# A change to a kernel

A Trainium2 kernel in raw Bass. Each change is traced through the code before it is run; then its result is given, and at the end why.

## The inputs

From the reference program:

~~~python
D_MODEL = 1024
BATCH = 1
SEQ = 256
DEPTH = 1
GLA_HEADS = 4
GLA_DK = 128
GLA_DV = 256
GLA_RANK = 16
GLA_TAU = 16.0
GLA_CHUNK = 64
MOBA_HEADS = 8
MOBA_DH = 64
MOBA_BLOCK = 256
MOBA_TOPK = 3
MOBA_Q_CHUNK = 16
REL_BUCKETS = 32
REL_MAX_DIST = 128
D_FF = 2816
CONV_W = 3
EPS = 1e-6
N_BRANCHES = 2
NEG_INF = -1e30
GLA_QK_W = GLA_HEADS * GLA_DK
GLA_V_W = GLA_HEADS * GLA_DV
MOBA_W = MOBA_HEADS * MOBA_DH
IN_SPLITS = (GLA_QK_W, GLA_QK_W, GLA_V_W, GLA_V_W, GLA_RANK, MOBA_W, MOBA_W, MOBA_W, N_BRANCHES * D_MODEL)
D_IN = 2 * GLA_QK_W + 2 * GLA_V_W + GLA_RANK + 3 * MOBA_W + N_BRANCHES * D_MODEL
D_MIX = D_MODEL
SB_HEADS = 8
SB_HEAD_DIM = 64
SB_WIDTH = SB_HEADS * SB_HEAD_DIM
POOL_WINDOWS = (2, 4, 8, 16)
POOL_GROUPS = len(POOL_WINDOWS)
POOL_WIDTH = D_MIX - SB_WIDTH
POOL_GROUP_DIM = POOL_WIDTH // POOL_GROUPS
IN_PROJ_COLS = 3 * SB_WIDTH + POOL_WIDTH
Q_BLOCK = 128
N_MEM = 256
MEM_HEADS = 4
MEM_HEAD_DIM = D_MODEL // MEM_HEADS
N_EXPERTS = 32
TOP_K = 4
def setup_inputs(seed=0):
    out = dict(first_inputs(seed))
    for name, value in second_inputs(seed + 1).items():
        if name != "x":
            out[name + "_2"] = value
    for name, value in third_inputs(seed + 2).items():
        if name != "x":
            out[name + "_3"] = value
    return out
def setup_inputs(seed=0):
    import zlib
    import numpy as np
    out = dict(_drawn_inputs(seed))
    spreads = {}
    factors = {'g_mem_q_2': 3.033,
     'b_expert_in_2': 5.637,
     'b_expert_out_2': 5.234,
     'l0_ffn1_norm_3': 3.948,
     'l0_a_q_norm_3': 8.0,
     'l0_a_k_norm_3': 8.0,
     'l0_idx_k_norm_3': 4.017,
     'l0_b_q_norm_3': 6.838,
     'l0_b_k_norm_3': 7.09,
     'l0_b_lq1_3': 3.402,
     'l0_b_lk1_3': 4.471,
     'l0_b_subln_3': 5.632,
     'l0_mem_norm_3': 8.0,
     'l0_mem_src_norm_3': 8.0,
     'l0_mem_q_norm_3': 8.0,
     'l0_mem_k_norm_3': 8.0,
     'l0_ffn2_norm_3': 7.668,
     'l1_ffn1_norm_3': 8.0,
     'l1_mix_norm_3': 8.0,
     'l1_c_q_norm_3': 8.0,
     'l1_c_k_norm_3': 8.0,
     'l1_c_rel_bias_3': 2.872,
     'l1_mem_norm_3': 8.0,
     'l1_mem_src_norm_3': 8.0,
     'l1_mem_q_norm_3': 8.0,
     'l1_mem_k_norm_3': 8.0,
     'l1_ffn2_norm_3': 28.255}
    for name, (base, spread) in spreads.items():
        noise = np.random.default_rng([zlib.crc32(name.encode()), seed]).standard_normal(out[name].shape)
        drawn = base * np.exp(spread * noise) if base else spread * noise
        out[name] = jnp.asarray(drawn.astype(out[name].dtype))
    for name, factor in factors.items():
        out[name] = (out[name] * factor).astype(out[name].dtype)
    return out
~~~

## The kernel

This version passes the check below. Parts that the changes do not touch are left out, as marked.

~~~python
import math
from contextlib import ExitStack
import numpy as np
import concourse.bass as bass
from concourse import mybir
F32 = mybir.dt.float32
ALU = mybir.AluOpType
ACT = mybir.ActivationFunctionType
AX_X = mybir.AxisListType.X
P = 128
T = 256
D = 1024
KT = D // P
CH = 4096
SLOTS = 5
# ... lines 16 to 19 left out
E = 32
LOT = 64
# ... lines 22 to 28 left out
    at, out = 0, {}
# ... lines 30 to 77 left out
    first = np.arange(16)
# ... lines 79 to 99 left out
def columns(w):
    n = w.shape[1] // 512
    return w.reshape(KT, P, n, 512).transpose(2, 1, 0, 3).reshape(n, P, CH)
# ... lines 103 to 112 left out
def stream_of(a):
# ... lines 114 to 129 left out
    for l in ("l0", "l1"):
        g = lambda n: f(f"{l}_{n}_3")
        out += [up_pairs(g("ffn1_wg"), g("ffn1_wu")), rows_22(g("ffn1_wd"))]
        w = g("w_in")
# ... lines 134 to 140 stand in the diff
        out += [w[::-1] if l == "l0" else w, columns(g("mem_wq")), rows(g("mem_wo"))]
        out += [up_pairs(g("ffn2_wg"), g("ffn2_wu")), rows_22(g("ffn2_wd"))]
    out += [by_head(half) for l in ("l0", "l1") for half in np.split(f(f"{l}_mem_wkv_3"), 2, 1)]
# ... lines 144 to 180 left out
class Banks:
    def __init__(self, filled, emptied):
        self.filled, self.emptied = filled, emptied
        self.fills, self.of = [0] * 8, {}
    def begin(self, pe, key, bank):
        n = self.fills[bank]
        if n:
            pe.wait_ge(self.emptied[bank], n)
        self.fills[bank] += 1
        self.of[key] = (bank, n)
        return bank
    def skip(self, bank, times):
        self.fills[bank] += times
    def wait_filled(self, eng, key):
        bank, n = self.of[key]
        eng.wait_ge(self.filled[bank], n + 1)
        return bank
    def wait_emptied(self, eng, key):
        bank, n = self.of[key]
        eng.wait_ge(self.emptied[bank], n + 1)
def build(nc, stream, small_d, const_d, onehot_d, x_d, mem2_d, mem3_d, b_down_d, tables_d, out_d):
    n_chunks = stream.shape[0] - 4
    with ExitStack() as ctx:
        def sb(name, cols, parts=P):
            return ctx.enter_context(nc.sbuf_tensor(f"sb_{name}", [parts, cols], F32))
        WEIGHTS = sb("weights", SLOTS * CH + 2 * 1024 + KT * T)
        WEIGHT_PLACES = (0, 1, 4, 2, 3)
        W = [WEIGHTS[:, s * CH:(s + 1) * CH] for s in WEIGHT_PLACES]
        EX, TR, O = (WEIGHTS[:, SLOTS * CH + a:SLOTS * CH + b] for a, b in ((0, 1024), (1024, 2048), (2048, 4096)))
        X, H, SQ = sb("x", KT * T), sb("h", KT * T), sb("squares", KT * T)
        Q, K, R = sb("q", KT * T), sb("k", KT * T), sb("r", KT * T)
        V = sb("v", 3072)
        A = sb("a", 8192)
        W.append(A[:, 0:CH])
        A_SLOT = SLOTS
        RSTD, RSTD_X, BOTH_GAINS = sb("rstd", T + 2), sb("rstd_x", T), sb("both_gains", 19)
# ... lines 217 to 219 left out
        PS = [ctx.enter_context(nc.psum_tensor(f"ps{b}", [P, 512], F32)) for b in range(8)]
        sems = {}
        def sem(name):
            if name not in sems:
                sems[name] = ctx.enter_context(nc.semaphore(name))
            return sems[name]
        banks = Banks([sem(f"bank{b}_filled") for b in range(8)], [sem(f"bank{b}_emptied") for b in range(8)])
        loaded = [sem(f"slot{s}_loaded") for s in range(SLOTS + 1)]
# ... lines 228 to 232 left out
        def rows_sem(n, j):
            return sem(f"rows{n}_{j}_loaded")
        def S(name, a=0, b=None):
# ... lines 236 to 240 left out
        def tile(buf, i, n=1):
            return buf[:, i * T:(i + n) * T]
        def tiles(buf, n, first=0):
# ... lines 244 to 246 left out
        FACTOR, TOKEN_FACTOR = RSTD[:, 0:T], [RSTD[:, T + t:T + t + 1] for t in range(2)]
        SOURCE2 = A[:, 22 * T:30 * T]
        MEMORY_WEIGHTS = small[:, SMALL["w_pool"][0]:SMALL["w_lr_up"][1]]
# ... lines 250 to 253 left out
        HOMES = [WEIGHTS[:, 2 * CH:4 * CH], WEIGHTS[:, 0:2 * CH], A[:, :], WEIGHTS[:, 4 * CH:6 * CH]]
        MOE_HOMES = len(HOMES)
        EXPERT_ROW = 2 * CH
        by_pairs = bass.AP(tensor=stream.tensor, offset=0, ap=[[P * EXPERT_ROW, 6 * E // 2], [EXPERT_ROW, P], [1, EXPERT_ROW]])
        by_experts = bass.AP(tensor=stream.tensor, offset=0, ap=[[CH, 6 * E * P - 2 * P + 2], [EXPERT_ROW, P], [1, CH]])
# ... lines 259 to 264 stand in the diff
            return lambda i: S(name, i if each else 0, (i if each else 0) + 1)
# ... lines 266 to 317 left out
        def half(buf, first, h, lo=0, n=T):
# ... lines 319 to 345 left out
        def keys(causal, t):
# ... lines 347 to 352 left out
        GLA = dict(EP=A[:, 4096:5120], EN=A[:, 5120:6144], KE=A[:, 6144:7168], KTOK=A[:, 7168:8192],
# ... lines 354 to 366 left out
        def stick(h, kind):
            at = (4 * (h % 2) + kind) * 512
# ... lines 369 to 376 left out
        PAIR = 2 * LOT
# ... lines 378 to 393 left out
        class Lots:
# ... lines 395 to 398 left out
            def sem(self, name):
                return sem(f"{self.tag}_{name}")
            def fill(self, i, bank, k):
                return i * self.fills[bank] + (self.base[bank] + k + (self.memory if bank == 1 else 0))
            def wait_filled(self, eng, i, fill):
                eng.wait_ge(self.filled[fill[0]], self.fill(i, *fill) + 1)
            def wait_emptied(self, eng, i, fill):
                eng.wait_ge(self.emptied[fill[0]], self.fill(i, *fill) + 1)
        first_lots = Lots("expert", banks.filled, banks.emptied, [0] * 4, 1, [sem(f"home{i}_loaded") for i in range(MOE_HOMES)], 1,
                          released)
        more_lots = Lots("more", [sem(f"more_bank{b}_filled") for b in range(4)],
                         [sem(f"more_bank{b}_emptied") for b in range(4)], [1] * 4, 0,
                         [sem(f"more_home{i}_loaded") for i in range(MOE_HOMES)], 2, sem("more_chunks_released"))
# ... lines 412 to 416 left out
        IDX_W_T = tile(R, 6)
        SCORE, LEFT, LAM = A[:, 6144:6656], A[:, 6656:7168], R[:, 5 * T:5 * T + 128]
        COMBINED = [(Q[:, 0:1024], Q[:, 1024:2048], K[:, 0:1024]), (K[:, 1024:2048], O[:, 0:1024], O[:, 1024:2048])]
        TOKEN_SUMS, KEPT = [V[:, i * 512:(i + 1) * 512] for i in range(4)], [V[:, (8 + i) * T:(9 + i) * T] for i in range(4)]
        PROJECTED = {"b1": [("ka", 0), ("va", 0), ("va", 1), ("qb", 0), ("kb", 0), ("vb", 0), ("ra", 0), ("ra", 1)],
                     "b2": [("u2", 0), ("k2", 0), ("v2", 0)]}
        BY_TOKEN = {"va": lambda t: V[:, t * 1536:t * 1536 + 1024], "vb": lambda t: V[:, t * 1536 + 1024:(t + 1) * 1536],
                    "v2": lambda t: V[:, 2048 + t * 512:2560 + t * 512]}
# ... lines 425 to 432 stand in the diff
        FOUR_SPARE = {"b1": spare, "b2": spare, "l0": four, "l1": four}
        SUMS_AT = {"b1": W[PRE_SLOTS + 1][:, 0:2048], "b2": W[PRE_SLOTS + 1][:, 0:2048], "l0": A[:, 6144:8192], "l1": R[:, 0:2048]}
        kept_early = [W[PRE_SLOTS + 1][:, 2048 + i * T:2048 + (i + 1) * T] for i in range(4)]
        kept_late = [TR[:, i * T:(i + 1) * T] for i in range(4)]
        PROJECT_KEPT = {"b1": kept_early, "b2": kept_early, "l0": kept_late, "l1": kept_late}
        CONV_COMBINED = [tuple(W[PRE_SLOTS][:, i * 1024:(i + 1) * 1024] for i in range(3)),
# ... lines 439 to 444 stand in the diff
            for name, c in PROJECTED[l]:
# ... lines 446 to 470 left out
        def memory_loaded(eng, kind, l):
            eng.wait_ge(sem(f"memory_{kind}_loaded"), {"keys": 16, "values": 32}[kind] * {"l0": 1, "l1": 2}[l])
        block = ctx.enter_context(nc.Block())
        @block.tensor
        def _(pe):
# ... lines 476 to 479 left out
            half_used = [None]
            last_load, sevens, token_sets = [None], [0], [0]
            def mm(out, lhsT, rhs, start, stop, skip=False):
                ins = pe.matmul(out, lhsT, rhs, start=start, stop=stop, skip_group_check=skip)
                if pending[0]:
                    ins.then_inc(released, pending[0])
                    pending[0] = 0
                    return None
                return ins
            def next_chunk():
                c = chunk[0]
                chunk[0] += 1
                moe_end = MOE_FIRST + MOE_CHUNKS * E
                if c < MOE_FIRST:
                    slot, nth = early_slots[c], early_slots[:c].count(early_slots[c])
                else:
                    slot = late_order[(c - moe_end) % SLOTS]
                    nth = (c - moe_end) // SLOTS + loads_early[slot]
                if c:
                    pe.wait_ge(loaded[slot], 16 * (nth + 1))
                last_load[0] = (slot, nth)
                return W[slot]
            def end_chunk():
                pending[0] = 1
# ... lines 504 to 507 left out
            def fm(name, src, chunks, pairs=False, norm=None, between={}):
                for c in range(chunks):
                    w = next_chunk()
                    for u in range(2):
                        b = ring_bank((name, 2 * c + u))
                        first = norm and c == u == 0
                        if name == "qa" and u:
                            pe.wait_ge(loaded[0], 16)
# ... lines 516 to 548 left out
            def tm_unit(name, src, u):
# ... lines 550 to 556 left out
                if u % 2:
                    end_chunk()
            def memory_unit(name, src, u):
                n = 4 if name == "mem2" else 2
                if u < n:
# ... lines 562 to 567 stand in the diff
                    for t in range(2):
                        b = ring_bank((name, 2 * c + t))
# ... lines 570 to 602 left out
            def layer_out(l, js, ms=range(KT)):
                name, src = f"{l}_w_out", tiles(O, 8) if l == "l1" else tiles(O, 4, 4) + tiles(O, 4)
# ... lines 605 to 612 left out
                for j, m in order:
                    if m == ms[0] and l == "l0":
                        if j >= 4:
                            banks.wait_emptied(pe, ("dsa", "out", j - 4))
                        elif j % 2 == 0:
                            norm_part(pe, "l0_nsub", j // 2)
                    elif m == ms[0]:
                        banks.wait_emptied(pe, ("band", "out", j))
# ... lines 621 to 659 left out
            def sums(name, at=None):
                n = NORMS[name]
                begin_norm(name)
                groups = n["n"] // n["group"]
                for u in range(-(-groups // 2)):
                    b = ring_bank((name, u)) if at is None else banks.begin(pe, (name, u), at[u])
                    for g in range(2 * u, min(2 * u + 2, groups)):
                        for k in range(n["group"]):
                            i = g * n["group"] + k
                            if i % 2 == 0:
                                pe.wait_ge(sem("norm_squares"), squares_number[name] + i // 2 + 1)
                            ins = mm(PS[b][:, (g % 2) * T:(g % 2 + 1) * T], n["mat"],
                                     tile(SQ, g * n["group"] + k), k == 0, k == n["group"] - 1)
                    ins.then_inc(banks.filled[b], 1)
# ... lines 674 to 803 left out
                def begin(role):
                    j = ("common", "fifth", "second", "fourth").index(role)
                    return banks.begin(pe, (name, role, c), 4 + j if i % 2 == 0 else 7 - j)
# ... lines 807 to 1117 left out
            banks.wait_emptied(pe, ("v2", "common", 0))
            for i in range(8 + 2):
# ... lines 1120 to 1128 left out
                if 1 <= i <= 8:
                    hh = i - 1
                    b = banks.begin(pe, ("sb_after", hh), 6)
                    pe.wait_ge(sem("sb_stay"), hh + 1)
# ... lines 1133 to 1144 left out
                if i >= 2:
                    hh = i - 2
                    values("sb", dict(causal=True, dh=64, v=lambda h_, s: V[:, 2048 + s * 512 + 64 * h_:2048 + s * 512 + 64 * h_ + 64]), hh,
                           stick(hh, 3), lambda: pe.wait_ge(sem("sb_w"), hh + 1))
                if i == 8:
                    sums("n_pool")
            down("w_out2", tiles(O[:, 4 * T:], 4) + tiles(O, 4),
                 ready=lambda k: k % 2 == 0 and norm_part(pe, "n_pool" if k < 4 else "n_sb", k % 4 // 2),
                 between={1: lambda: sums("n_sb")})
# ... lines 1154 to 1186 left out
            def spread(first=False, last=False):
                for m in range(KT):
                    ins = pe.matmul(PS[4 + m // 2][:, (m % 2) * T:(m % 2 + 1) * T], Y_TOK[:, m * P:(m + 1) * P],
                                    SPREAD, start=first and m % 2 == 0, stop=last, skip_group_check=True)
                    begun = ins if m == 0 else begun
                    if last and m % 2:
                        ins.then_inc(banks.filled[4 + m // 2], 1)
                return begun
# ... lines 1195 to 1204 left out
            def pair(two, p, L, first=False, last=False):
                i = two * 2 + p
                used = [0]
                def begin(fill):
                    pe.wait_ge(L.emptied[fill[0]], L.fill(i, *fill))
                    return PS[fill[0]]
                def weights():
                    n = MOE_CHUNKS * p + used[0]
                    used[0] += 1
# ... lines 1214 to 1219 stand in the diff
                def turn(c):
                    L.wait_emptied(pe, i, MULTIPLIED[c])
                    ps = begin(TURNED[c])
# ... lines 1223 to 1239 left out
                def memory_head():
                    pe.wait_ge(sem("memory_scaled"), i + 1)
                    ps = begin(MEMORY)
                    of = lambda k: MEMORY_WEIGHTS[:, k * P:(k + 1) * P]
# ... lines 1244 to 1258 left out
                def release(ins):
                    freed[0] += 1
# ... lines 1261 to 1267 stand in the diff
                    for t in range(2):
                        ins = pe.transpose(ps[:, t * P:(t + 1) * P], PICK_G[:, t * PAIR:(t + 1) * PAIR], ident)
                        if t == 0 and not last:
                            release(ins)
                    ins.then_inc(L.filled[GATES_TURNED[0]], 1)
                for c in range(4):
                    w = weights()
                    ps = begin(MULTIPLIED[c])
                    for k in range(KT):
# ... lines 1277 to 1279 left out
                            first_gates()
# ... lines 1281 to 1297 stand in the diff
                for c in range(2):
# ... lines 1299 to 1361 left out
            spread(last=True).then_inc(released, 1)
            ring[0] = 0
            for l in ("l0", "l1"):
                swiglu(l, 1)
                begin_norm(f"{l}_nmix")
                fm(f"{l}_q", h, 1, norm=f"{l}_nmix", between={0: lambda: late_sums(f"{l}_nmix")})
                project_seven(l, 0)
# ... lines 1369 to 1377 stand in the diff
                    for k in range(KT):
                        ins = mm(PS[b][:, 0:T], w[:, k * 512:k * 512 + P], h[k], k == 0, k == KT - 1)
                    ins.then_inc(banks.filled[b], 1)
                    b = ring_bank("iw")
                    for k in range(KT):
                        j = k % 4
                        ins = mm(PS[b][j * E:(j + 1) * E, 0:T], w[:, k * 512 + P:k * 512 + P + E], h[k],
# ... lines 1385 to 1396 stand in the diff
                    for t in range(2):
                        for hp in range(0, 4, 2):
                            bs = [banks.begin(pe, ("idx", t, hp + m), 4 + hp + m) for m in range(2)]
                            for j in range(2):
                                for m, b in enumerate(bs):
                                    hh = index_head(hp + m, j)
                                    r0 = 64 * (hh % 2)
                                    ins = mm(PS[b][:, j * T:j * T + (t + 1) * P], half(R, 0, hh, t * P, P),
                                             R[r0:r0 + 64, 4 * T:4 * T + (t + 1) * P], True, True)
                                    if j:
# ... lines 1407 to 1414 stand in the diff
                            bs = [ring_bank(("diff", "logits", i, m)) for m in range(2)]
                            for b in bs:
                                biases(b, 8 + i)
                            for t in range(2):
                                for m, b in enumerate(bs):
                                    ins = mm(PS[b][:, keys(True, t)], half(Q, 4, 2 * i + m, t * P, P),
# ... lines 1421 to 1433 stand in the diff
                    ring[0] += -ring[0] % 4
                    def dsa_fill(p):
                        if p == 0:
# ... lines 1437 to 1454 stand in the diff
                layer_out(l, (5,))
# ... lines 1456 to 1460 left out
        def _(act):
# ... lines 1462 to 1469 left out
            act.dma_start(W[0][:, CH // 2:], first[:, CH // 2:]).then_inc(loaded[0], 16)
            alr = slice(*SMALL["w_alr"])
            act.dma_start(small[:, alr], small_d[:, alr]).then_inc(sem("alr_loaded"), 16)
            def copy_scaled(key, dst, factor):
                b = banks.wait_filled(act, key)
                act.activation(dst, PS[b][:, :], ACT.Identity, scale=factor).then_inc(banks.emptied[b], 1)
            def copy(key, dst, src=lambda b: PS[b][:, :], func=ACT.Copy, scale=1.0):
                b = banks.wait_filled(act, key)
                act.activation(dst, src(b), func, scale=scale).then_inc(banks.emptied[b], 1)
# ... lines 1479 to 1492 left out
            def squares_only(name, ready):
                n = NORMS[name]
                if last_norm[0]:
                    squares_free(act, last_norm[0])
                last_norm[0] = name
                for part in range(norm_parts(name)):
                    ready(act, part)
                    cols = slice(2 * part * T, min(2 * part + 2, n["n"]) * T)
                    if "first" in n:
                        for i in (2 * part, 2 * part + 1):
                            act.activation(tile(SQ, i), tile(n["src"], i), ACT.Square, scale=n["first"]["gain"](i))
                        act.activation(R[:, cols], n["src"][:, cols], ACT.Square).then_inc(sem("norm_squares"), 1)
                    else:
                        act.activation(SQ[:, cols], n["src"][:, cols], ACT.Square).then_inc(sem("norm_squares"), 1)
# ... lines 1507 to 1509 left out
            def roots(name, units=None):
                n = NORMS[name]
                groups = n["n"] // n["group"]
                if name in BY_LOG:
                    logs_and_exps()
                for u in range(-(-groups // 2)) if units is None else units:
                    g = min(2, groups - 2 * u)
                    b = banks.wait_filled(act, (name, u))
                    sums_ = tile(SQ, 2 * u, g)
                    if name not in BY_LOG:
                        act.activation(sums_, PS[b][:, 0:g * T], ACT.Sqrt, bias=n["eps"],
                                       scale=n["inv"]).then_inc(banks.emptied[b], 1)
                        continue
                    link(act.activation(sums_, PS[b][:, 0:g * T], ACT.Ln, bias=n["eps"], scale=n["inv"]))
                    act.activation(sums_, sums_, ACT.Exp, scale=-0.5).then_inc(banks.emptied[b], 1)
# ... lines 1525 to 1546 left out
            def softmax(name):
                a = ATT[name]
                n = a["heads"]
                for i in range(n + 3):
                    if i < n:
                        act.wait_ge(sem(f"{name}_max"), i + 1)
                        b, _ = banks.of[(name, "logits", i)]
# ... lines 1554 to 1738 left out
            for c in range(1, BY_SEVEN):
# ... lines 1740 to 1747 left out
                if c > 1:
                    banks.wait_emptied(act, ("conv", "common", c - 1))
# ... lines 1750 to 1757 left out
                if c in (1, 5):
                    name = {1: "n_memkv2", 5: "n_mem3"}[c]
                    squares_only(name, lambda eng, part: eng.wait_ge(sem(f"{name}_loaded"), 16))
# ... lines 1761 to 1773 left out
            for i in range(8 + 1):
# ... lines 1775 to 1787 left out
                if i >= 1:
                    hh = i - 1
                    banks.wait_emptied(act, ("sb_after", hh))
# ... lines 1791 to 1856 left out
            for l in ("l0", "l1"):
                swiglu(l, 1, before)
                squares_only(f"{l}_nmix", x_ready(f"{l}_ffn1_down"))
                late_root(f"{l}_nmix")
                project_kept(l, 0)
# ... lines 1862 to 1879 stand in the diff
                    for t in range(2):
                        for hp in range(4):
# ... lines 1882 to 1884 left out
                            by_head = lambda ap: ap.rearrange("p (j k) -> p j k", j=2)[:, :, 0:(t + 1) * P]
# ... lines 1886 to 1897 stand in the diff
                            copy(("diff", "turned", i - 1), tr(i - 1)[:, 0:384], lambda b: PS[b][:, 0:384])
                        if i >= 2:
                            copy(("diff", "out", i - 2), tile(O, 4 + i - 2), lambda b: PS[b][:, 0:T])
                    squares_only("l0_nsub", lambda eng, part: [banks.wait_emptied(eng, ("diff", "out", 2 * part + q)) for q in range(2)])
# ... lines 1902 to 1909 stand in the diff
                before = x_ready(f"{l}_ffn2_down")
        @block.vector
        def _(dve):
# ... lines 1913 to 1922 left out
            def norm_out(name):
                n = NORMS[name]
                groups = n["n"] // n["group"]
                for u in range(-(-groups // 2)):
                    banks.wait_emptied(dve, (name, u))
                    g = min(2, groups - 2 * u)
                    if name not in BY_LOG:
                        link(dve.reciprocal(tile(SQ, 2 * u, g), tile(SQ, 2 * u, g)))
                    for i in range(2 * u * n["group"], (2 * u + g) * n["group"]):
                        ins = dve.scalar_tensor_tensor(out=n["dst"][:, i * T:(i + 1) * T], in0=n["src"][:, i * T:(i + 1) * T],
                                                       scalar=n["gain"](i), in1=tile(SQ, i // n["group"]),
                                                       op0=ALU.mult, op1=ALU.mult)
                        if i % 2 or i == n["n"] - 1:
                            ins.then_inc(sem("norm_results"), 1)
# ... lines 1937 to 1966 left out
                    dve.scalar_tensor_tensor(out=tile(SQ, 0), in0=tile(R, 0), scalar=n["first"]["then"], in1=tile(SQ, 0),
                                             op0=ALU.mult, op1=ALU.add).then_inc(sem("squares_summed"), 1)
# ... lines 1969 to 2004 left out
            def scale_pair(key, dst, scale=None, row=FACTOR):
                b = banks.wait_filled(dve, key)
# ... lines 2007 to 2014 left out
            def scale_units(name, dst, units, scale=None):
                for u in units:
                    scale_pair((name, u), tile(dst, 2 * u, 2), scale)
# ... lines 2018 to 2043 left out
            def softmax_pairs(name, fill=lambda p: None):
                n = ATT[name]["heads"] // 2
                for p in range(n + 3):
                    for h in (2 * p, 2 * p + 1) if p < n else ():
                        b = banks.wait_filled(dve, (name, "logits", h))
                        maxima(b, h, True)
                        dve.tensor_scalar(stat("nmax", h), stat("max", h), -1.0, None, ALU.mult).then_inc(sem(f"{name}_max"), 1)
                    for h in (2 * p - 2, 2 * p - 1) if 1 <= p <= n else ():
                        banks.wait_emptied(dve, (name, "logits", h))
                        link(dve.reciprocal(stat("rec", h), stat("sum", h)))
                        for t in range(2):
                            e = ex(h)[:, keys(True, t)]
                            ins = dve.tensor_scalar(e, e, stat("rec", h)[:, t:t + 1], None, ALU.mult)
                        ins.then_inc(sem(f"{name}_probs"), 1)
                    fill(p)
# ... lines 2059 to 2551 left out
                dve.wait_ge(sem("memory_weights_loaded"), i * 16 + 16)
                dve.tensor_tensor(weights, weights, gains.unsqueeze(2).broadcast_to([P, KT, P]), ALU.mult
                                  ).then_inc(sem("memory_scaled"), 1)
            def memory_head(i, two, p, first):
                ps = PS[MEMORY[0]]
                first_lots.wait_filled(dve, i, MEMORY)
# ... lines 2558 to 2565 left out
                ins.then_inc(first_lots.emptied[MEMORY[0]], 1)
# ... lines 2567 to 2604 left out
                link_more(dve.tensor_scalar(MORE_HOME, MORE_E, C("home")[0:E, :], None, ALU.mult))
# ... lines 2606 to 2628 left out
            first_lots.wait_filled(dve, PAIRS - 1, RESULT[1])
            dve.tensor_copy(Y_TOK[:, 512:1024], PS[RESULT[1][0]][:, :]).then_inc(first_lots.emptied[RESULT[1][0]], 1)
            x_part = x_added_part("moe")
            for l in ("l0", "l1"):
                swiglu(l, 1, x_part)
                def prepare():
                    norm_done(dve, f"{l}_nmix")
                    sum_tokens([SUMS_AT[l][:, j * 512:(j + 1) * 512] for j in range(4)])
# ... lines 2637 to 2647 stand in the diff
                by_head = A[:, 0:heads * T].rearrange("p (h q) -> p h q", h=heads)
                dve.memset(by_head[0:64, :, 0:64], NEG).then_inc(sem("bias_masked"), 1)
                if l == "l0":
# ... lines 2651 to 2668 stand in the diff
                                                8 ** -0.5 * 0.125, ALU.mult, ALU.mult)
                    ins.then_inc(banks.emptied[b], 1)
                if l == "l0":
                    banks.wait_emptied(dve, "iw_turned")
                    for t in range(2):
                        sc = SCORE[:, t * T:t * T + (t + 1) * P]
                        for hp in range(4):
                            banks.wait_emptied(dve, ("idx", t, hp))
                            for j in range(2):
                                hh = index_head(hp, j)
# ... lines 2679 to 2697 left out
                    for i in range(4 + 1):
                        for m in range(2 if i else 0):
                            banks.wait_emptied(dve, ("diff", "logits", i - 1, m))
                        if i:
                            first, second = 2 * i - 2, 2 * i - 1
# ... lines 2703 to 2729 left out
                        dve.tensor_scalar(ATT["dsa"]["mask"][:, cols], LEFT[:, cols], -1.0, -NEG, ALU.add, ALU.mult
                                          ).then_inc(sem("dsa_mask"), 1)
# ... lines 2732 to 2741 left out
        def _(sp):
            def load(c, slot, dst):
                sp.dma_start(dst, stream[c]).then_inc(loaded[slot], 16)
# ... lines 2745 to 2757 left out
                    load(i * PRE_SLOTS + (before + s), s, W[s][:, :])
# ... lines 2759 to 2773 stand in the diff
                cols = slice(0, 2 * CH) if half is None else slice(half * CH, (half + 1) * CH)
                sp.dma_start(HOMES[n][:, cols], by_pairs[n][:, cols]).then_inc(done or first_lots.loaded[n], 16)
            banks.wait_emptied(sp, ("v2", "common", 0))
# ... lines 2777 to 2789 left out
            banks.wait_filled(sp, ("mem2_o", 3))
# ... lines 2791 to 2798 stand in the diff
            freed_before = MOE_FIRST + MOE_CHUNKS * E // 2
            tail = MOE_FIRST + MOE_CHUNKS * E
            sp.wait_ge(sem("counted"), 1)
            with sp.If(sp.value_load(NUMS[0:1, 0:1]) > LOT):
                sp.wait_ge(sem("more_listed"), 1)
                sp.wait_ge(released, MOE_FIRST + MOE_CHUNKS * PAIRS_FIRST)
                sp.sem_inc(more_lots.freed, MOE_HOMES)
                with sp.Fori(0, MORE_LOTS // 4) as d:
                    for p in range(2):
                        chunks = [sp.value_load(NUMS[0:1, bass.ds(d * 4 + (1 + MORE_LOTS + 2 * p + s), 1)], min_val=0,
                                                max_val=(E // 2 - 1) * 12 * P + 1) for s in range(2)]
                        for n in range(MOE_CHUNKS * p, MOE_CHUNKS * (p + 1)):
                            home = n % MOE_HOMES
                            sp.wait_ge(more_lots.freed, d * (2 * MOE_CHUNKS) + (n + 1))
                            for s in range(2):
                                sp.dma_start(HOMES[home][:, s * CH:(s + 1) * CH], by_experts[chunks[s] + (n - MOE_CHUNKS * p) * (2 * P)]
                                             ).then_inc(more_lots.loaded[home], 16)
                sp.wait_ge(more_lots.freed, MOE_HOMES + MOE_CHUNKS * MORE_LOTS // 2)
# ... lines 2817 to 2834 left out
        def _(pool):
            pool.wait_ge(loaded[1], 16)
# ... lines 2837 to 2860 left out
            pool.dma_start(MEMORY_WEIGHTS, memory_weights(0)).then_inc(sem("memory_weights_loaded"), 16)
# ... lines 2862 to 2864 left out
            pool.dma_start(H[:, :], mem3_d).then_inc(sem("memory_source_loaded"), 16)
            for i in range(PAIRS):
                first_lots.wait_filled(pool, i, MEMORY)
                if i + 1 < PAIRS:
                    pool.dma_start(MEMORY_WEIGHTS, memory_weights(i + 1)).then_inc(sem("memory_weights_loaded"), 16)
                first_lots.wait_emptied(pool, i, MEMORY)
                pool.dma_start(kept_d[i], MEMORY_HEAD[i % 2]
                               ).then_inc(sem(("memory_keys_stored", "memory_values_stored")[i % 2]), 16)
            for l in ("l0", "l1"):
                n = {"l0": 1, "l1": 2}[l]
                load_bias(n, {"l0": T5_HEADS, "l1": BAND_HEADS}[l],
                          lambda: banks.wait_filled(pool, (f"{l}_ffn1_down", 3)))
# ... lines 2877 to 2883 stand in the diff
                for t in range(2):
                    pool.dma_start(V[:, 2048 + t * 512:2560 + t * 512].rearrange("p (h n) -> p h n", h=4), heads(P * T + t * P)
# ... lines 2886 to 2908 left out
~~~

## The check

Each version is built for the chip and then run in the instruction-level simulator with its race detector on. The run must end, and the outputs must be finite and agree with the reference within bounds. A version can fail by a data race, a semaphore race, a deadlock, NaN or inf, wrong values, a read of memory that it has not written, or a refusal by the build. The simulator fills memory that was never written with NaN and refuses most reads of bytes that still belong to an earlier tile.

## Change 1, to the kernel above

~~~diff
--- before.py
+++ after.py
@@ -134,7 +134,7 @@
         if l == "l0":
             aq, ak, av, iq, ik, iw, bq, bk, bv = np.split(w, np.cumsum([512, 512, 512, 512, 64, 8, 512, 512]), 1)
             misc = np.concatenate([ik, ik, iw, np.zeros((D, 512 - 136), w.dtype)], 1)
-            out += [columns(x) for x in (aq, bq, ak, bk, av, bv, misc, iq)]
+            out += [columns(x) for x in (aq, bq, ak, bk, misc, iq, bv, av)]
         else:
             out += [columns(w)]
         w = rows(g("w_out"))
@@ -259,6 +259,7 @@
         MOE_FIRST = 35 + 14
         MOE_CHUNKS = 6
         IN_ROWS = range(2 * MOE_CHUNKS - 3, 2 * MOE_CHUNKS)
+        REFILLED = range(MOE_HOMES, MOE_HOMES + 3)
         def full(name, src, gain, dst, eps=eps6):
             return dict(name=name, src=src, n=KT, group=KT, mat=ones, inv=1.0 / D, eps=eps, gain=gain, dst=dst)
         def gain_of(name, each=True):
@@ -425,8 +426,7 @@
         BY_FEATURE = {"ka": (K, None), "qb": (Q[:, 4 * T:], 0.125), "kb": (K[:, 4 * T:], None), "ra": (R, None),
                       "u2": (R, None), "k2": (R[:, 4 * T:], None)}
         for l in ("l0", "l1"):
-            PROJECTED[l] = [(f"{l}_q", 1), (f"{l}_k", 0), (f"{l}_k", 1), (f"{l}_v", 0), (f"{l}_v", 1)]
-            BY_TOKEN[f"{l}_v"] = lambda t: V[:, t * 1024:(t + 1) * 1024]
+            PROJECTED[l] = [(f"{l}_q", 1), (f"{l}_k", 0), (f"{l}_k", 1)]
             BY_FEATURE[f"{l}_q"], BY_FEATURE[f"{l}_k"] = (Q, None), (K, None)
         four = [O[:, 0:1024], O[:, 1024:2048], V[:, 2048:3072], EX[:, :]]
         spare = [W[PRE_SLOTS][:, i * 1024:(i + 1) * 1024] for i in range(4)]
@@ -439,6 +439,7 @@
                          (W[PRE_SLOTS][:, 3072:4096], W[PRE_SLOTS + 1][:, 3072:4096], K[:, 0:1024])]
         CONV_TOKENS = W[PRE_SLOTS + 1][:, 1024:3072]
         CONV_UPS, CONV_SUMS = [Q[:, 0:1024], Q[:, 1024:2048]], [EX[:, :], W[PRE_SLOTS + 1][:, 0:1024]]
+        VALUE_BANKS = {"l0": (4, 5, 4, 5), "l1": (6, 7, 4, 4)}
         BY_LOG = ("n_pool", "n_sb", "l0_nq", "l0_nk", "l1_nq", "l1_nk", "l0_nsub", "l0_nmk", "l1_nmk")
         SCALED_BEFORE, n_scaled = {}, 0
         for l in ("b1", "b2", "l0", "l1"):
@@ -562,6 +563,23 @@
                     fm_unit(f"{name}_k", src, u)
                 else:
                     tm_unit(f"{name}_v", src, u - n)
+            def value_half(l, n):
+                c, t, second = n // 4, n // 2 % 2, n % 2
+                key = (f"{l}_v", c, t)
+                if n % 4 == 0:
+                    half_used[0] = next_chunk()
+                if not second:
+                    banks.begin(pe, key, VALUE_BANKS[l][n // 2])
+                w, (b, _) = half_used[0], banks.of[key]
+                for k in range(4 * second, 4 * second + 4):
+                    ins = mm(PS[b][:, :], tile(H, k)[:, t * P:(t + 1) * P], w[:, k * 512:(k + 1) * 512], k == 0, k == KT - 1, True)
+                if second:
+                    ins.then_inc(banks.filled[b], 1)
+                if n % 4 == 3:
+                    end_chunk()
+            def values_ready(l, c):
+                for t in range(2):
+                    banks.wait_emptied(pe, (f"{l}_v", c, t))
             def tm(name, src, chunks, cols=512, at=0, between={}):
                 for c in range(chunks):
                     w = next_chunk()
@@ -1214,6 +1232,9 @@
                     home = n % MOE_HOMES
                     if first and n == 2:
                         pe.wait_ge(sem("home2_begun"), 16)
+                    if first and n in REFILLED:
+                        for j in range(3):
+                            pe.wait_ge(rows_sem(n - MOE_HOMES, j), 16)
                     if not (last and n in IN_ROWS):
                         pe.wait_ge(L.loaded[home], (two * 3 + (n // MOE_HOMES + 1)) * (16 * L.transfers))
                     return [lambda at, cols, e=e: HOMES[home][:, e * CH + at:e * CH + at + cols] for e in range(2)]
@@ -1261,7 +1282,7 @@
                     ins.then_inc(L.freed, 1)
                 def rows_loaded(c, j):
                     if last and MOE_CHUNKS * p + c in IN_ROWS:
-                        pe.wait_ge(rows_sem(MOE_CHUNKS * p + c, j), 16)
+                        pe.wait_ge(rows_sem(MOE_CHUNKS * p + c - IN_ROWS[0], j), 32 if j < 3 else 16)
                 def gates_turned():
                     pe.wait_ge(L.sem("picked_gates"), i + 1)
                     ps = begin(GATES_TURNED)
@@ -1281,17 +1302,22 @@
                         for e in range(2):
                             ins = pe.matmul(ps[own[e], :], XG[:, k * PAIR + e * LOT:k * PAIR + (e + 1) * LOT],
                                             w[e](k * 512, 512), start=k == 0, stop=k == KT - 1)
+                            if first and c == 1 and k == e == 0:
+                                release(ins)
+                            if first and c + MOE_HOMES in REFILLED and k in (2, 4, 6) and e == 0:
+                                ins.then_inc(sem("quarters_read"), 1)
                     ins.then_inc(L.filled[MULTIPLIED[c][0]], 1)
                     if c:
                         release(turn(c - 1))
-                        continue
-                    if first:
+                    if first and c == 3:
                         for m in range(4):
                             banks.begin(pe, ("moe", m), 4 + m)
                         banks.wait_emptied(pe, "gates_turned")
                         pe.wait_ge(sem("b_down_loaded"), 16)
-                    release(spread(first))
-                    if first:
+                        spread(first)
+                    if c == 0 and not first:
+                        release(spread())
+                    if first and c == 0:
                         pe.wait_ge(sem("memory_source_loaded"), 16)
                         memory_head()
                 ps = [begin(fill) for fill in RESULT]
@@ -1369,9 +1395,6 @@
                 project_seven(l, 1)
                 sums(f"{l}_nq")
                 project_seven(l, 2)
-                project_seven(l, 3)
-                sums(f"{l}_nk")
-                project_seven(l, 4)
                 if l == "l0":
                     w = next_chunk()
                     b = ring_bank("ik")
@@ -1385,12 +1408,13 @@
                                  k < 4, k >= 4, True)
                     ins.then_inc(banks.filled[b], 1)
                     end_chunk()
-                    fm("iq", h, 1, between={0: lambda: sums("l0_nik")})
+                    fm("iq", h, 1, between={0: lambda: sums("l0_nk")})
                     banks.wait_emptied(pe, "iw")
                     b = ring_bank("iw_turned")
                     for t in range(2):
                         ins = mm(PS[b][:, t * 8:t * 8 + 8], IDX_W_T[:, t * P:(t + 1) * P], C("stacked", 0, 8), True, True)
                     ins.then_inc(banks.filled[b], 1)
+                    sums("l0_nik")
                     norm_done(pe, "l0_nik")
                     for u in range(2):
                         banks.wait_emptied(pe, ("iq", u))
@@ -1407,8 +1431,6 @@
                                         ins.then_inc(banks.filled[b], 1)
                     norm_done(pe, "l0_nq")
                     norm_done(pe, "l0_nk")
-                    for c in range(2):
-                        banks.wait_emptied(pe, ("l0_v", "common", c))
                     pe.wait_ge(sem("bias_masked"), 1)
                     for i in range(4 + 2):
                         if i < 4:
@@ -1421,13 +1443,19 @@
                                              half(K, 4, 2 * i + m, 0, P * (t + 1)), False, True, True)
                                     if t:
                                         ins.then_inc(banks.filled[b], 1)
+                        for n in {0: (0, 1), 1: (2,)}.get(i, (i + 2,)):
+                            value_half(l, n)
                         if 1 <= i <= 4:
                             hh = i - 1
                             b = banks.begin(pe, ("diff", "turned", hh), 6)
                             pe.wait_ge(sem("diff_probs"), hh + 1)
                             turn_probs(b, ex(2 * hh), True).then_inc(banks.filled[b], 1)
+                            if i == 1:
+                                value_half(l, 3)
                         if i >= 2:
                             hh = i - 2
+                            if hh == 0:
+                                values_ready(l, 0)
                             values("diff", dict(causal=True, dh=128, v=lambda h_, s: V[:, s * 1024 + 512 + P * h_:s * 1024 + 640 + P * h_]),
                                    hh, tr(hh), lambda: banks.wait_emptied(pe, ("diff", "turned", hh)))
                     pe.wait_ge(sem("dsa_mask"), 2)
@@ -1437,18 +1465,23 @@
                             sums("l0_nsub", (5, 6))
                         if p >= 4:
                             layer_out(l, *OUT_IN_TAIL[p - 4])
-                    softmax_pairs("dsa", dsa_fill)
+                    softmax_pairs("dsa", dsa_fill, lambda p: values_ready("l0", 1) if p == 3 else None)
                 else:
+                    value_half(l, 0)
+                    value_half(l, 1)
+                    sums("l1_nk")
+                    value_half(l, 2)
                     pe.wait_ge(sem("bias_masked"), 2)
                     ring[0] += -ring[0] % 4
                     def band_ready(p):
                         if p % 2 == 0 and p < 8:
                             norm_part(pe, "l1_nk", p // 2)
-                        if p == 3:
-                            for c in range(2):
-                                banks.wait_emptied(pe, ("l1_v", "common", c))
+                        if p in (3, 7):
+                            values_ready("l1", p // 4)
                     def band_fill(p):
-                        if p > 7:
+                        if p < 5:
+                            value_half(l, p + 3)
+                        elif p > 7:
                             layer_out(l, *OUT_IN_TAIL[p - 8])
                     softmax_pairs("band", band_fill, band_ready)
                 sums(f"{l}_nmk", (5, 6))
@@ -1862,18 +1895,21 @@
                 project_kept(l, 1)
                 squares_only(f"{l}_nq", lambda eng, part: banks.wait_emptied(eng, (f"{l}_q", part)) if part < 2 else
                              units_scaled(eng, f"{l}_q", part - 1))
-                project_kept(l, 2)
-                roots(f"{l}_nq")
+                project_kept(l, 2, lambda: roots(f"{l}_nq"))
                 token_factors(f"{l}_nmix")
-                project_kept(l, 3)
                 squares_only(f"{l}_nk", lambda eng, part: units_scaled(eng, f"{l}_k", part + 1))
-                project_kept(l, 4, lambda: roots(f"{l}_nk", (0, 1)))
-                roots(f"{l}_nk", (2, 3))
+                def value_out(c, t):
+                    at = t * 1024 + (512 * (1 - c) if l == "l0" else 512 * c)
+                    copy_scaled((f"{l}_v", c, t), V[:, at:at + 512], TOKEN_FACTOR[t])
+                if l == "l1":
+                    value_out(0, 0)
+                    roots("l1_nk")
                 if l == "l0":
+                    copy("iw", IDX_W_T, lambda b: PS[b][:, 0:T])
+                    roots("l0_nk")
                     act.wait_ge(sem("lam_sums"), 1)
                     act.activation(ST[:, 24:26], ST[:, 22:24], ACT.Exp).then_inc(sem("lam_exp"), 1)
                     squares_only("l0_nik", lambda eng, part: banks.wait_emptied(eng, "ik"))
-                    copy("iw", IDX_W_T, lambda b: PS[b][:, 0:T])
                     roots("l0_nik")
                     for u in range(2):
                         banks.wait_emptied(act, ("iq", u))
@@ -1886,12 +1922,16 @@
                             copy(("idx", t, hp), by_head(ex(hp)), lambda b: by_head(PS[b][:, :]), func=ACT.Relu)
                     act.wait_ge(sem("idx_added"), 8)
                     for i in range(4 + 2):
+                        if i == 1:
+                            value_out(0, 0)
                         for m in range(2 if i < 4 else 0):
                             act.wait_ge(sem("diff_max"), 2 * i + m + 1)
                             b, _ = banks.of[("diff", "logits", i, m)]
                             if i >= 2:
                                 banks.wait_filled(act, ("diff", "turned", i - 2))
                             exps(2 * i + m, b, True)
+                        if i in (2, 4, 5):
+                            value_out(*{2: (0, 1), 4: (1, 0), 5: (1, 1)}[i])
                         if 1 <= i <= 4:
                             if i >= 3:
                                 banks.wait_filled(act, ("diff", "out", i - 3))
@@ -1902,8 +1942,12 @@
                     softmax_pairs("dsa", lambda p: roots("l0_nsub") if p == 0 else
                                   squares_only("l0_nmk", lambda eng, part: memory_loaded(eng, "keys", "l0")) if p == 4 else None)
                 else:
-                    softmax_pairs("band", lambda p: squares_only(
-                        "l1_nmk", lambda eng, part: memory_loaded(eng, "keys", "l1")) if p == 8 else None)
+                    def band_fill(p):
+                        if p in (0, 2, 4):
+                            value_out(*{0: (0, 1), 2: (1, 0), 4: (1, 1)}[p])
+                        if p == 8:
+                            squares_only("l1_nmk", lambda eng, part: memory_loaded(eng, "keys", "l1"))
+                    softmax_pairs("band", band_fill)
                 roots(f"{l}_nmk")
                 memory(l, f"{l}_nmem", x_ready(f"{l}_w_out"))
                 swiglu(l, 2, x_ready(f"{l}_mem_o"))
@@ -2637,11 +2681,11 @@
                     project_combine(l, 0)
                 late_norm(f"{l}_nmix", seven_added(f"{l}_ffn1_down", 0.5), prepare)
                 scale_units(f"{l}_q", Q, range(2))
-                for i in range(3):
+                for i in range(2):
                     project_combine(l, i + 1)
                     project_out(l, i)
                 norm_out(f"{l}_nq")
-                project_combine(l, 4)
+                project_out(l, 2)
                 nb = {"l0": 1, "l1": 2}[l]
                 heads = {"l0": T5_HEADS, "l1": BAND_HEADS}[l]
                 dve.wait_ge(sem("bias_loaded"), 16 * (nb + 1))
@@ -2651,18 +2695,18 @@
                     dve.tensor_tensor(LAM[:, 0:64], S("lam", 0, 64), S("lam", 64, 128), ALU.mult)
                     link(dve.tensor_tensor(LAM[:, 64:128], S("lam", 128, 192), S("lam", 192, 256), ALU.mult))
                     dve.tensor_reduce(ST[:, 22:24], LAM.rearrange("p (a b) -> p a b", a=2), AX_X, ALU.add).then_inc(sem("lam_sums"), 1)
-                project_out(l, 3)
-                norm_out(f"{l}_nk")
-                project_out(l, 4)
+                if l == "l1":
+                    norm_out("l1_nk")
                 if l == "l0":
+                    b = banks.wait_filled(dve, "ik")
+                    dve.tensor_tensor(tile(R, 4), PS[b][:, 0:T], FACTOR, ALU.mult).then_inc(banks.emptied[b], 1)
+                    scale_units("iq", R, [0])
+                    norm_out("l0_nk")
+                    scale_units("iq", R, [1])
                     dve.wait_ge(sem("lam_exp"), 1)
                     link(dve.tensor_tensor(ST[:, 28:29], ST[:, 25:26], ST[:, 24:25], ALU.subtract))
                     link(dve.tensor_scalar(ST[:, 29:30], ST[:, 28:29], -LAMBDA_INIT, None, ALU.add))
-                    b = banks.wait_filled(dve, "ik")
-                    dve.tensor_tensor(tile(R, 4), PS[b][:, 0:T], FACTOR, ALU.mult).then_inc(banks.emptied[b], 1)
-                    scale_units("iq", R, [0])
                     norm_out("l0_nik")
-                    scale_units("iq", R, [1])
                     b = banks.wait_filled(dve, "iw_turned")
                     for t in range(2):
                         ins = dve.tensor_scalar(IDX_W[:, t * 8:t * 8 + 8], PS[b][:, t * 8:t * 8 + 8], TOKEN_FACTOR[t],
@@ -2759,15 +2803,15 @@
             def early(c, freed):
                 sp.wait_ge(released, freed)
                 load(before + c, early_slots[c], W[early_slots[c]][:, :])
+            quarter = lambda ap, j: ap.rearrange("p (e j n) -> p e j n", e=2, j=4)[:, :, j, :]
             def load_pair(d, p, last=False):
                 for n in range(MOE_CHUNKS * p, MOE_CHUNKS * (p + 1)):
                     home = n % MOE_HOMES
                     sp.wait_ge(released, d * (2 * MOE_CHUNKS) + (MOE_FIRST + n + 1 - MOE_HOMES))
                     if last and n in IN_ROWS:
-                        quarter = lambda ap, j: ap.rearrange("p (e j n) -> p e j n", e=2, j=4)[:, :, j, :]
                         for j in range(4):
                             sp.dma_start(quarter(HOMES[home], j), quarter(by_pairs[d * (2 * MOE_CHUNKS) + n], j)
-                                         ).then_inc(rows_sem(n, j), 16)
+                                         ).then_inc(rows_sem(n - IN_ROWS[0], j), 16)
                         continue
                     sp.dma_start(HOMES[home], by_pairs[d * (2 * MOE_CHUNKS) + n]).then_inc(first_lots.loaded[home], 16)
             def first_home(n, half=None, done=None):
@@ -2791,8 +2835,14 @@
             first_home(3)
             for n in range(MOE_HOMES, 2 * MOE_CHUNKS):
                 home = n % MOE_HOMES
+                for j in range(3 if n in REFILLED else 0):
+                    sp.wait_ge(sem("quarters_read"), 3 * (n - MOE_HOMES) + j + 1)
+                    sp.dma_start(quarter(HOMES[home], j), quarter(by_pairs[n], j)).then_inc(rows_sem(n - MOE_HOMES, j), 16)
                 sp.wait_ge(released, MOE_FIRST + n - MOE_HOMES + 1)
-                sp.dma_start(HOMES[home], by_pairs[n]).then_inc(first_lots.loaded[home], 16)
+                if n in REFILLED:
+                    sp.dma_start(quarter(HOMES[home], 3), quarter(by_pairs[n], 3)).then_inc(first_lots.loaded[home], 16)
+                else:
+                    sp.dma_start(HOMES[home], by_pairs[n]).then_inc(first_lots.loaded[home], 16)
             with sp.Fori(1, PAIRS_FIRST // 2) as d:
                 load_pair(d, 0)
                 load_pair(d, 1)
@@ -2877,7 +2927,7 @@
                 if l == "l0":
                     for kind in ("keys", "values"):
                         pool.wait_ge(sem(f"memory_{kind}_stored"), 16 * (PAIRS // 2))
-                banks.wait_filled(pool, {"l0": ("idx", 1, 3), "l1": ("l1_v", "common", 1)}[l])
+                banks.wait_filled(pool, {"l0": ("idx", 1, 3), "l1": ("l1_k", "common", 1)}[l])
                 heads = lambda at: bass.AP(tensor=kept_d.tensor, offset=(n - 1) * 8 * P * T + at, ap=[[T, P], [2 * P * T, 4], [1, P]])
                 keys_src = bass.AP(tensor=kept_d.tensor, offset=(n - 1) * 8 * P * T, ap=[[T, P], [2 * P * T, 4], [1, T]])
                 pool.dma_start(R[:, 0:4 * T].rearrange("p (h t) -> p h t", h=4), keys_src).then_inc(sem("memory_keys_loaded"), 16)
~~~

### Trace

1. Inventory, in the diff's order.
 - `stream_of`: l0 column order becomes aq, bq, ak, bk, misc, iq, bv, av.
 - `REFILLED = range(4, 7)`.
 - `PROJECTED[l]` loses the two v entries; `BY_TOKEN` loses l0_v and l1_v.
 - `VALUE_BANKS`: l0 (4,5,4,5), l1 (6,7,4,4).
 - `value_half`, `values_ready` on PE: read H and a weight slot, write one bank over two calls.
 - `weights()`: for `first and n in REFILLED`, three `rows_sem` waits.
 - `rows_loaded`: rows semaphores renumbered from `IN_ROWS[0]`, threshold 32 for j<3.
 - Expert loop: new `quarters_read` increments, chunk 0's release moved, the first `spread` moved to c=3.
 - PE layer code: v sevens removed, l0_nk and l0_nik sums moved, value halves threaded into diff and band.
 - ACT: `value_out` into V, iw copy and nk roots moved. DVE: the matching order.
 - SP: `load_pair` renumbered, refills of homes 0 to 2 in quarters. Pool: waits on `("l1_k", "common", 1)`.

2. Stream order. After aq, PE takes bq, ak and bk in `project_seven` 0 to 2, then misc, then iq, then value chunk 0 (bv) and chunk 1 (av). `value_out` for l0 uses 512*(1-c): bv lands at 512, av at 0. The diff values read `s * 1024 + 512 + P * h_`, which is bv. For l1 the natural order q, k, v gives 512*c. Layout agrees.

3. `VALUE_BANKS` in l0. PE takes n=0,1 at i=0, then 2 and 3 at i=1, then 4, 5, 6, 7 at i=2 to 5. Bank 4 is filled at n=1 and begun again at n=4. ACT empties it at i=1, before that. Bank 5 is filled at n=3, emptied by ACT at i=2 and begun at n=6, i=4. At PE i=2, `values_ready(l, 0)` needs `value_out(0, 1)`; ACT reaches it after exps of i=2, which need logits 2 and turned 0, both earlier on PE. ACT at i=5 takes (1,1), filled by n=7 ahead of the values of i=5. No cycle.

4. Does split accumulation hold? In `value_half`, start is k==0 only and stop is k==7. In l0, turned banks are 6 and logits use the ring, so no printed group opens in bank 4 or 5 between the halves. `mm` may return None after `end_chunk`, but the increment hangs on the fourth matmul of a half, so only the first could be swallowed. In l1, n=0,1, sums, 2, then p+3 for p=0..4 gives 3..7. The banks that band's softmax uses, and where its fill stands, are left out; nothing is concluded there.

5. The iq stretch. Ring order, if `between` runs after unit 0: ik, iw, iq0, four nk units, iq1, iw_turned, nik. nk1 needs ik emptied and nk3 needs iq0 emptied: DVE does both before `norm_out("l0_nk")`. nk2 needs iw emptied: ACT's copy now stands before `roots("l0_nk")`. iq1 needs nk0 emptied by the roots. lam_sums precedes the lam exp, and DVE waits for lam_exp only after iq1. The body that decides the position of `between` is left out; the DVE order [0], norm, [1] fits the unit reading.

6. Expert matmuls. For c=0, 1, 2 of the first pair, increments hang on k=2, 4, 6 with e=0. The Trainium skill's TensorE page says matmuls complete in program order, so at k=2 both experts have read k=0,1. A quarter is 1024 columns of each expert, exactly k=2j and 2j+1. SP waits 3*(n-4)+j+1: 1,2,3 for n=4; 4,5,6 for n=5; 7,8,9 for n=6. Overwriting is therefore safe. Quarter 3 waits for `released`; chunk 0's release moved to c=1, k=e=0, after all of chunk 0. The release count is still one per chunk.

7. Threshold of `rows_loaded`. rows semaphores 0 to 2, j<3, get 16 from the refill and 16 from the last pair, so 32 is right. j=3 gets its first increment only in the last pair, since the refill's fourth quarter goes to `first_lots.loaded[home]`. The loaded counts remain 16 per refill.

8. Who waits for the refilled quarters before reading? Index n in `weights()` is `MOE_CHUNKS * p + used[0]`. With p=0, six uses give n=0..5; n=4 and 5 are in REFILLED and wait for rows 0 and rows 1. n=6 arises only with p=1, used=0. Is `first` true there? `first` guards `banks.begin(pe, ("moe", m), 4 + m)` and `start=first and m % 2 == 0` in `spread`. A second true pair would begin banks 4 to 7 again, waiting for an emptying that cannot come before the result, and would restart the accumulation. The guard `if first and n == 2` also needs p=0. So `first` belongs to pair 0 alone, though the call lines are left out.

9. The n=6 read followed with numbers. home = 6 % 4 = 2. SP sends quarters 0, 1, 2 of `by_pairs[6]` into `HOMES[2]` with rows_sem(2, 0..2), and quarter 3 with loaded[2]. PE in pair 1 skips `if first and n in REFILLED` and waits only `L.loaded[2] >= (0 + 1 + 1) * 16 = 32`. That 32 is one initial load plus quarter 3. PE then reads `w[e](k * 512, 512)` from k=0, which lies in quarter 0.

10. Does issuing quarters 0 to 2 earlier on SP close it? The skill's DMA page says completion is not FIFO per issuing engine, and that only the full semaphore count means all data landed. The strongly ordered increment is per SDMA engine and is no stated substitute for a wait. The next waits on rows_sem(2, j) are the last pair's at 32, far after this read. Nothing printed orders three DMA writes of `HOMES[2]` before these matmuls.

11. Remaining places. Pool's new l1 wait again names the last seven of the list, at an even index as before; the readers of R and V inside it are left out. `load_pair`'s `quarter` lambda merely moved outward.

12. Weighing. The missing wait at n=6 occurs on every schedule as an unordered write and read pair, and it comes in the expert phase, before the layer code whose hidden band banks leave some doubt. The quarters probably land in time numerically, so the race detector would be what stops the run. Forecast: a data race on home 2 between the SP quarter loads and the first chunk of the second pair.

Verdict before the run: it fails with a data race (chance of passing: 12 in 100).

### Result

The version passed the check. It also gave the right result on a Trainium2 chip.

## Why change 1 passed

A near version failed with a data race:

~~~text
RaceCondition: Single-core race (core 0)
READ(sb_small) without proper synchronization with prior op WRITE(sb_small) that updates memory_weights_loaded to 32, but this READ only waited on memory_weights_loaded >= 16. The prior op is SDMA packets on SWDGE queue 0 (qPoolDynamic) engines 0,1,2,3,4,5,6,7,8,9,10,11,12,13,14,15 (#11 on engine 0).
Prior Instruction I-19093 :  PL DMACopy wait:S[bank1_filled]>=26 out=[dt.float32@sb_small_set+1368:[[2828, 128], [1, 1024]]] in=[dt.float32@stream_set+174063616:[[4096, 128], [1, 1024]]] queue=qPoolDynamic mode=Copy oob_is_err=True cce_op=AluOpType.bypass single_packet=False ant_dge_precooked=False  update:S[memory_weights_loaded]+=16
[cut]
~~~

From that version to this one:

~~~diff
--- before.py
+++ after.py
@@ -1318,5 +1318,5 @@
                     if c == 0 and not first:
                         release(spread())
-                    if first:
+                    if first and c == 0:
                         pe.wait_ge(sem("memory_source_loaded"), 16)
                         memory_head()
~~~

The easiest place to break was the expert loop, where the old `continue` kept everything below it to chunk 0. With `continue` gone, `if first and c == 0:` must keep `memory_head()` to one call. The near version has `if first:`, so its first pair calls it at c=0, 1, 2 and 3.

Pool reloads `MEMORY_WEIGHTS` after `first_lots.wait_filled(pool, i, MEMORY)`. The message shows that DMA waiting for `bank1_filled` >= 26 and raising `memory_weights_loaded` to 32. For the weights, a repeated `memory_head` waits only for `memory_scaled` >= 1, which rests on load 16, so it reads `sb_small` against the reload. The message omits the reader; likely it is such a PE read. One call leaves no read after the fill that Pool waits for.

The feared n=6 read also holds. The DMA page calls the semaphore increment a strongly ordered write, landing only after every earlier write from that SDMA engine. The four quarters go out in order from SP with one shape over 128 partitions, hence 16 engines each and, by that page's swizzle, the same split. `loaded[2]` reaching 32 therefore covers quarters 0 to 2. The rule comes from the skill page; the pass agrees.

The trace in hindsight. Step 10 went wrong. It used "completion is not FIFO per issuing engine" and dismissed the strongly ordered increment as "no stated substitute for a wait". The page's counterexample is a later DMA on one engine after an earlier one on sixteen. Here `quarter(HOMES[home], j)` has the same shape for every j, so each of the sixteen increments behind quarter 3 follows that engine's share of quarters 0 to 2. Comparing the engine counts would have closed it. Step 9 counts the waits correctly. Step 12 inherits the error of step 10: an absent `rows_sem` wait is not an absent order.

No step visited the removed `continue`. Step 1 noted only the moved release and `spread`. Listing the statements that `continue` had guarded leads to `if first and c == 0:` before `memory_head()`, and to the Pool reload that a second call would race.

To carry over. When a `continue` is removed from a loop, check that each statement it skipped has its own guard. When a wait covers only the last of several HWDGE loads that go out in order from one issuing engine, as here from SP, compare the SDMA engines each uses before calling the earlier ones unordered.
